# A change to a kernel

A Trainium2 kernel in raw Bass. Each change is traced through the code before it is run; then its result is given, and at the end why.

## The inputs

From the reference program:

~~~python
D_MODEL = 1024
BATCH = 1
SEQ = 128
DEPTH = 1
DEC_BATCH = 1
DEC_SEQ = 512
PAST_LEN = 128
GRID_W = 64
HEAD_DIM = 64
N_Q_HEADS = 8
N_KV_HEADS = 2
GQA_GROUP = N_Q_HEADS // N_KV_HEADS
D_ATTN = N_Q_HEADS * HEAD_DIM
D_KV = N_KV_HEADS * HEAD_DIM
RWKV_HEAD = 64
N_RWKV_HEADS = 8
D_RWKV = N_RWKV_HEADS * RWKV_HEAD
DECAY_LORA = 32
AAA_LORA = 32
GATE_LORA = 96
D_RWKV_IN = 3 * D_RWKV + 2 * DECAY_LORA + 2 * AAA_LORA + GATE_LORA
D_IN = D_ATTN + 2 * D_KV + D_RWKV_IN
D_MIX = D_ATTN + D_RWKV
RWKV_SPLITS = [D_RWKV, 2 * D_RWKV, 3 * D_RWKV, 3 * D_RWKV + 2 * DECAY_LORA, 3 * D_RWKV + 2 * DECAY_LORA + 2 * AAA_LORA]
N_GROUPS = 4
EXPERTS_PER_GROUP = 4
N_EXPERTS = N_GROUPS * EXPERTS_PER_GROUP
TOP_K_FINE = 2
D_EXPERT = 512
Q_BLOCK = 128
ROPE_THETA = 10000.0
NORM_EPS = 1e-6
GN_EPS = 64e-5
DECAY_SCALE = 0.6065306597
kernel_name = 'hymba_gqa_rwkv7_hmoe_diffusion_step'
~~~

The reference program's inputs, by name, type and shape:

~~~text
x_prompt: float32 [1, 128, 1024]
x_sample: float32 [1, 512, 1024]
cache_k: float32 [1, 1, 128, 2, 64]
cache_v: float32 [1, 1, 128, 2, 64]
state_rwkv: float32 [1, 1, 2, 8, 64, 64]
c: float32 [1, 1024]
c_ctx: float32 [1024]
w_mod: float32 [1, 1024, 6144]
b_mod: float32 [1, 6144]
norm1_g: float32 [1, 1024]
norm2_g: float32 [1, 1024]
w_in: float32 [1, 1024, 2528]
mu_shift: float32 [1, 2, 1760]
q_norm_g: float32 [1, 64]
k_norm_g: float32 [1, 64]
w0: float32 [1, 2, 512]
w_lora_up: float32 [1, 2, 32, 512]
a0: float32 [1, 2, 512]
a_lora_up: float32 [1, 2, 32, 512]
g_lora_up: float32 [1, 96, 512]
k_k: float32 [1, 512]
k_a: float32 [1, 512]
r_k: float32 [1, 8, 64]
ln_x_g: float32 [1, 512]
ln_x_b: float32 [1, 512]
w_out: float32 [1, 1024, 1024]
router_c: float32 [1, 1024, 4]
router_c_b: float32 [1, 4]
router_f: float32 [1, 1024, 16]
router_f_b: float32 [1, 16]
exp_gate: float32 [1, 16, 1024, 512]
exp_up: float32 [1, 16, 1024, 512]
exp_down: float32 [1, 16, 512, 1024]
~~~

## The kernel

This version passes the check below. Parts that the changes do not touch are left out, as marked.

~~~python
from contextlib import ExitStack
import numpy as np
import concourse.bass as bass
from concourse import mybir
F32 = mybir.dt.float32
I32 = mybir.dt.int32
ACT = mybir.ActivationFunctionType
ALU = mybir.AluOpType
AX = mybir.AxisListType
P = 128
D = 1024
KT = D // P
T_CTX, T_LAT = 128, 512
T = T_CTX + T_LAT
NTT = T // P
# ... lines 16 to 21 left out
D_RWKV = 512
NC4 = D_RWKV // P
LORA_IN = 128
GATE_LORA = 96
NET = 14
C = 64
NCH = T // C
DS = 0.6065306597
NG, EPG, NE = 4, 4, 16
FE = 512
QROWS = 32
CAPQ = (4, 3, 5, 2, 2, 4, 2, 2, 4, 3, 3, 3, 3, 4, 2, 2)
FIXED = (1, 0)
RANK_OF = (14, 15, 0, 8, 9, 1, 10, 11, 2, 4, 5, 6, 7, 3, 12, 13)
NR = sum(CAPQ) // 4
NOV = 12
SPARE_ROW = NE * T
# ... lines 39 to 44 left out
    at = 0
# ... lines 46 to 108 left out
class Chain:
    def __init__(self, eng, sem):
        self.eng, self.sem, self.n = eng, sem, 0
    def __call__(self, ins):
        self.n += 1
        ins.then_inc(self.sem, 1)
        self.eng.wait_ge(self.sem, self.n)
def build(nc, x_prompt, x_sample, cache_k, cache_v, state_rwkv, c, c_ctx, w_mod, b_mod, norm1_g, norm2_g, w_in,
# ... lines 117 to 120 left out
    with ctx:
        phase_sems = []
        def sem(name):
            one = nc.alloc_semaphore(name)
            phase_sems.append(one)
            return one
        top = [0]
        arena = ctx.enter_context(nc.sbuf_tensor("arena", [P, 53000], F32))
        ps = ctx.enter_context(nc.psum_tensor("ps", [P, 8, 512], F32))
        def view(at, *shape):
            n = int(np.prod(shape))
            assert at + n <= 53000, (at, n)
            v = arena[:, at:at + n]
            if len(shape) == 1:
                return v
            names = "abcdef"[:len(shape)]
            return v.rearrange("p (%s) -> p %s" % (" ".join(names), " ".join(names)), **dict(zip(names, shape)))
# ... lines 138 to 142 left out
        def cst(name, *shape):
            a, n = _CONST[name]
            v = const[:, a:a + n]
            if len(shape) < 2:
                return v
            names = "abcdef"[:len(shape)]
            return v.rearrange("p (%s) -> p %s" % (" ".join(names), " ".join(names)), **dict(zip(names, shape)))
# ... lines 150 to 161 left out
        LORA_AT = top[0]
        lora_w = take(D_RWKV)
        take(D_RWKV)
        lora_a = take(D_RWKV)
# ... lines 166 to 180 left out
        CB = top[0]
# ... lines 182 to 187 left out
        xg_d = nc.dram_tensor("gathered_tokens", (SPARE_ROW + P, D), F32, kind="Internal").ap()
        yg_d = nc.dram_tensor("expert_outputs", ((NR + NOV) * P, D), F32, kind="Internal").ap()
        mod_d = nc.dram_tensor("mod_scratch", (2, 4 * D), F32, kind="Internal").ap()
        MIX_SUMS_END = R + 4 * T + T + PAST + 8 * NC4 * T + 2 * NTT * D_RWKV + 24 * P + T + 120
        at = R
        xs = view(at, NTT, D); at += NTT * D
        shift1 = view(at, 2, D); gain1 = view(at + 2 * D, 2, D); at += 4 * D
        ring = view(at, 3, KT, 512); at += 3 * KT * 512
        hT = view(at, KT, T); at += KT * T
        htmp = view(at, 2, D); at += 2 * D
        raw = view(at, 2, T + 4); at += 2 * (T + 4)
        cond = view(at, 2, 2, KT); at += 4 * KT
        modrow = view(at, 2, 512); at += 1024
# ... lines 201 to 206 stand in the diff
        order1 = [(("mod", 0), 0), (("mod", 1), 1), (("mod", 2), 2), (("mod", 3), 0), (("qkv", 0), 1), (("qkv", 1), 2),
                  (("rw", 3), 0), (("rw", 0), 1), (("mod2", 0), 2), (("mod2", 1), 0), (("rw", 1), 2), (("mod2", 2), 0),
# ... lines 209 to 225 left out
        ld_const, ld_const2, ld_small, ld_ring0, ld_ring1, ld_ring2 = (
            sem(n) for n in ("ld_const", "ld_const2", "ld_small", "ld_ring0", "ld_ring1", "ld_ring2"))
# ... lines 228 to 243 left out
        at = max(at, MIX_SUMS_END)
# ... lines 245 to 247 left out
        lora_in, gate_in = rws[:, 12, :], rws[:, 13, :]
        lw_in = view(CB + NET * T + NCH * NC4 * C, T)
        ksq = view(R + NTT * D + 640, NC4, T)
        rk40 = view(LORA_AT + 3 * D_RWKV, P)
        ksq_ok, n_mm, n_ok, nstd_ok, rec_ok, tanh_ok, ones_row = (sem(n) for n in (
# ... lines 253 to 265 left out
        small = [
# ... lines 267 to 283 left out
        with nc.Block() as block:
            @block.sync
            def _(sp):
                for n, (what, slot) in enumerate(order1):
                    src, w = chunk_of(what)
                    if held_by[what]:
# ... lines 290 to 292 left out
                        elif kind == "qkv":
                            sp.wait_ge(qkv_mm, 2 * NTT)
                        elif kind == "rw":
                            sp.wait_ge(rw_mm, 2 + 4 * ((j + 1) % 4))
                        else:
                            sp.wait_ge(mod2_mm, j + 1)
                    sp.dma_start(ring[:, slot, :, 0:w], src).then_inc(ld_ring[slot], 16)
# ... lines 300 to 305 stand in the diff
                sp.wait_ge(qn_ok, 1)
# ... lines 307 to 315 left out
            @block.gpsimd
# ... lines 317 to 329 stand in the diff
                            "(j n) -> j n", n=512)).then_inc(ld_brow[g], 16)
# ... lines 331 to 336 left out
            def _(act):
# ... lines 338 to 345 left out
                def mod_copy(j):
# ... lines 347 to 349 left out
                    act.activation(modrow[:, j % 2, :], ps[:, j, :], ACT.Copy).then_inc(mod_cp, 1)
# ... lines 351 to 358 left out
                for j in range(2):
                    mod_copy(2 + j)
                    for cc in range(2):
                        act.wait_ge(bc_mm, 4 + 2 * j + cc + 1)
                        act.activation(shift1[:, cc, 512 * j:512 * (j + 1)], ps[:, 4 + 2 * j + cc, :], ACT.Copy).then_inc(bc_ok, 1)
                def h_turned(tt):
                    act.wait_ge(hT_mm, tt + 1)
                    b = 2 * (tt % 2)
                    act.activation(hT[:, :, tt * P:(tt + 1) * P],
                                   ps[:, b:b + 2, :].rearrange("p b (k t) -> p (b k) t", t=P), ACT.Copy).then_inc(hT_ok, 1)
                def q_out(tt):
                    act.wait_ge(qkv_mm, 2 * tt + 1)
                    act.activation(qk[:, tt, 0:512], ps[:, 4 + 2 * (tt % 2), :], ACT.Copy).then_inc(q_ok, 1)
# ... lines 372 to 384 left out
                def qk_turned(tt):
                    act.wait_ge(tq_mm, tt + 1)
                    if tt == 0:
                        act.activation(kT[:, T:T + PAST], ps[:, 6, P:2 * P], ACT.Copy)
# ... lines 389 to 395 stand in the diff
                    u = n % 2
# ... lines 397 to 401 left out
                    act.activation(raw[0:m, u, 1:129], ps[0:m, 2 + u, 0:T_CTX], ACT.Copy)
                    act.activation(raw[0:m, u, 130:642], ps[0:m, u, :], ACT.Copy)
                    act.activation(rws[0:m, e, 0:T_CTX], ps[0:m, 2 + u, 0:T_CTX], ACT.Copy, scale=mu_c0[0:m, e:e + 1])
                    act.activation(rws[0:m, e, T_CTX:], ps[0:m, u, :], ACT.Copy, scale=mu_c0[0:m, e:e + 1]).then_inc(raw_ok, 1)
                    if 1 <= n <= NTT:
                        qk_turned(n - 1)
                    if n in COPY_AT:
                        g = COPY_AT[n]
                        act.wait_ge(mod2_mm, 4 * g + 4)
                        act.activation(modrow[:, g, :], ps[:, 4 + g, :], ACT.Copy).then_inc(mod2_cp, 1)
                    if n == 7:
                        act.wait_ge(qn_ok, NTT)
# ... lines 414 to 421 stand in the diff
                        for c4 in range(NC4):
# ... lines 423 to 427 left out
            def _(dve):
# ... lines 429 to 446 left out
                def scaled(tt):
# ... lines 448 to 450 left out
                    dve.tensor_scalar(ssq[:, one], ssq[:, one], 1.0 / D, EPS, ALU.mult, ALU.add).then_inc(var_ok, 1)
# ... lines 452 to 473 left out
                        kv_out(tt - 2)
# ... lines 475 to 481 stand in the diff
                        ins = dve.tensor_tensor(mu_c0[0:m, lo:hi], mu_c0[0:m, lo:hi], mu[0:m, z, lo:hi], ALU.subtract)
                        ch(ins) if z == 0 or lo == 0 else ins.then_inc(mu_ready, 1)
# ... lines 484 to 486 left out
                ch(dve.tensor_reduce(hss.rearrange("p a b -> p (a b)"), sq.rearrange("p a (h d) -> p (a h) d", d=HD), AX.X, ALU.add))
# ... lines 488 to 490 left out
                def turned_heads(tt):
# ... lines 492 to 495 left out
                    ch(dve.tensor_tensor(r1, qk[:, tt, :].rearrange("p (h d) -> p h d", d=HD),
                                         hrs[:, tt, :].unsqueeze(2).to_broadcast([P, 10, HD]), ALU.mult))
                    if tt == 0:
                        for g in range(2):
                            dve.tensor_tensor(q_out[:, g], r1[:, 4 * g:4 * g + 4], gq.unsqueeze(1).to_broadcast([P, 4, HD]), ALU.mult)
                        dve.tensor_tensor(xh[:, 8:10], r1[:, 8:10], gk.unsqueeze(1).to_broadcast([P, 2, HD]), ALU.mult).then_inc(qn_ok, 1)
# ... lines 502 to 510 left out
                    for k in range(4):
                        ins = dve.tensor_tensor(o4[:, :, k, :], x4[:, :, k ^ 1, :],
# ... lines 513 to 519 left out
                for n, e in enumerate(E_ORDER):
                    m = P if e < NET - 1 else GATE_LORA
                    dve.wait_ge(raw_ok, n + 1)
                    r_, o = raw[0:m, n % 2, :], rws[0:m, e, :]
                    for k, off in ((0, 0), (1, 2)):
                        for (a, b), base in (((0, T_CTX), 0), ((T_CTX, T), T_CTX + 1)):
                            ins = dve.scalar_tensor_tensor(o[:, a:b], r_[:, base + off:base + off + b - a],
                                                           mu[0:m, k, e:e + 1], o[:, a:b], ALU.mult, ALU.add)
                            if k == 1 and a:
                                ins.then_inc(shift_ok, 1)
# ... lines 530 to 533 left out
                    if n == NTT:
                        for z in range(2):
                            dve.memset(lw_in[64 * z + 32:64 * z + 33, :], 1.0).then_inc(ones_row, 1)
# ... lines 537 to 555 left out
            def _(pe):
# ... lines 557 to 622 left out
                    mm.then_inc(n_mm, 1)
                def turn_heads(tt):
# ... lines 625 to 631 stand in the diff
                    pe.wait_ge(qn_ok, tt + 1)
                    pe.transpose(ps[:, 6, 0:P], qn[:, tt, 512:640], ident)
# ... lines 634 to 636 left out
                for n, e in enumerate(E_ORDER):
# ... lines 638 to 655 left out
                    for J in MOD2_AT.get(n, ()):
                        mod2(J)
        CHM = R + 4 * T + T + PAST
        chm = view(CHM, 2, NCH, NC4, 4, C)
        at = CHM + 8 * NC4 * T
        sigT = view(at, 2, NTT, D_RWKV)
        prob_c, probT_c = view(at, 2, 4, P), view(at + 8 * P, 2, 4, P); at += 2 * NTT * D_RWKV
        probT = view(at, 2, 2, 6, P); at += 2 * 2 * 6 * P
# ... lines 664 to 671 stand in the diff
        A_, R_, B_, K_ = range(4)
        def side_of(z, j):
# ... lines 674 to 680 stand in the diff
             "wl_mm", "sigw_ok", "al_mm", "siga_ok", "kf_ok", "cs_mm", "exps_ok", "bk_ok", "a_ok", "ops_done", "st_bo"))
        (xs_mm, cmax_ok, cexp_ok, cnorm_ok, ct_mm, ct_ok, cpv_mm, s_mm, max_ok, exp_ok, inv_ok, pt_mm, pt_ok, pv_mm, ev_ok, at_ok,
# ... lines 683 to 688 left out
        NP2 = len(PAIRS2)
# ... lines 690 to 693 left out
        def score_banks(g):
            return ps[:, 2 * g:2 * g + 2, :].rearrange("p b n -> p (b n)")[:, 0:640]
# ... lines 696 to 702 stand in the diff
            return NP2 - 1 if (i, g) == (NP2 - 1, 1) else i - 1 if g == 0 else -1
        def divisors(i):
            return probT[:, (i + 1) % 2, 0, 5] if i + 1 < NP2 else probT[:, i % 2, 1, 5]
# ... lines 706 to 712 left out
        STEPS = NCH
        NHEAD = 2 * NC4
        def chunk_at(z, s):
            f, n = (0, N_CTX) if s < N_CTX else (N_CTX, NCH - N_CTX)
# ... lines 717 to 722 left out
        def diagonal(v):
            return v.rearrange("p (b x) -> p b x", b=2)[:, :, 0:512].rearrange("p b (i j) -> p b i j", i=16)[:, :, :, 0:16]
# ... lines 725 to 736 left out
        def diag_out(act, to, banks, e0):
            return act.activation(to.rearrange("q c (p m) -> q p m c", p=2)[:, :, 4 * e0:4 * e0 + 8, :],
                                  ps[:, banks, 0:256].rearrange("q p (m c) -> q p m c", m=8), ACT.Copy, scale=-1.0)
        def solve(dve, ch, lo, hi):
            O = diagonal(Of)
            for i in range(lo, hi):
                pr = prod[:, :, 0:i, 0:i]
                column = Msf.rearrange("p (b x) -> p b x", b=2)[:, :, i:32 * i:32]
                ch(dve.tensor_tensor(pr, column.unsqueeze(2).to_broadcast([P, 2, i, i]),
                                     O[:, :, 0:i, 0:i].rearrange("p b j c -> p b c j"), ALU.mult))
                ch(dve.tensor_reduce(O[:, :, i, 0:i], pr, AX.X, ALU.add))
        MX0, MS0, OF0, PROD0 = (CB + n for n in (0, 1024, 2080, 3136))
        SOLVE_END = CB + 3648
        assert SOLVE_END <= CB + 8 * T
        Mx, Msf, Of, prod = view(MX0, 32, 32), view(MS0, 2 * 528), view(OF0, 2 * 528), view(PROD0, 2, 16, 16)
        EARLY = 11
        first_mm, first_out, ld_mask = sem("first_diag_mm"), sem("first_diag_ok"), sem("ld_mask")
        ROUND = ((0, 1, 2), (3, 4))
        PV = 6
# ... lines 756 to 773 stand in the diff
            @block.tensor
# ... lines 775 to 781 stand in the diff
                    for z in range(2):
                        r_ = slice(64 * z, 64 * z + 33)
                        pe.matmul(ps[:, 4 + 2 * (tt % 2) + z, :], lw_in[r_, tt * P:(tt + 1) * P], lora_w[r_, :], start=True, stop=True).then_inc(wl_mm, 1)
# ... lines 785 to 790 left out
                def bonus_sums(c4):
                    pe.wait_ge(rk_ok, c4 + 1)
                    if c4:
                        pe.wait_ge(bo_ok, c4)
                    for hf in range(2):
                        mm = pe.matmul(ps[:, 2 + hf, 0:T // 2], blockones, t_rk[c4 % 2][:, hf * T // 2:(hf + 1) * T // 2], start=True, stop=True)
                    mm.then_inc(bo_mm, 1)
                def spread_norm(c4):
# ... lines 799 to 801 left out
                    else:
                        pe.wait_ge(kk_ok, c4)
                    for tt in range(NTT):
                        mm = pe.matmul(ps[:, tt // 4, (tt % 4) * P:(tt % 4 + 1) * P], bsel[32 * c4:32 * c4 + 32, tt],
                                       rk40[32 * c4:32 * c4 + 32, :], start=True, stop=True)
# ... lines 807 to 821 stand in the diff
                                mm.then_inc(al_mm, 1)
                def running_sums(n, p):
                    c4, z = n // 2, 1 - n % 2
                    if n + p == 0:
                        pe.wait_ge(siga_ok, 2 * NC4)
                    else:
                        pe.wait_ge(exps_ok, 2 * n + p)
                    for i, tt in enumerate(ROUND[p]):
                        mm = pe.matmul(ps[:, 7, i * P:(i + 1) * P], sigT[:, z, tt, c4 * P:(c4 + 1) * P], upto[:, z], start=True, stop=True)
                    mm.then_inc(cs_mm, 1)
                def scores(i):
                    L, j = PAIRS2[i]
# ... lines 834 to 841 stand in the diff
                    for g in range(2):
                        pe.matmul(ps[:, 2 * g + 1, 0:PAST], group(qT, g)[:, j, tok], group(kT, g)[:, T:T + PAST],
                                  start=True, stop=True).then_inc(s_mm, 1)
                def ctx_scores(g):
                    if g == 0:
                        pe.wait_ge(exps_ok, 4 * NC4)
                    else:
                        pe.wait_ge(cexp_ok, 4)
                    for j in range(4):
                        mm = pe.matmul(ps[:, 7, j * P:(j + 1) * P], group(qT, g)[:, j, 0:P], group(kT, g)[:, 0:P], start=True, stop=True)
                    mm.then_inc(xs_mm, 1)
                def turn(i, g):
# ... lines 854 to 857 left out
                    else:
                        pe.wait_ge(siga_ok, 2 * NC4)
# ... lines 860 to 886 left out
                    spread_norm(c4)
# ... lines 888 to 910 stand in the diff
                pe.wait_ge(pt_ok, 2 * NP2)
# ... lines 912 to 915 left out
                values(NP2 - 1)
# ... lines 917 to 922 left out
            def _(act):
                def decays(k):
                    act.wait_ge(wl_mm, k + 1)
                    act.activation(sigT[:, k % 2, k // 2, :], ps[:, 4 + k % 4, :], ACT.Sigmoid).then_inc(sigw_ok, 1)
                def values_turned(tt):
                    act.wait_ge(vt_mm, tt + 1)
                    act.activation(vt[:, tt].rearrange("q p j n -> q j p n"), ps[:, tt % 2, :].rearrange("q (j p n) -> q j p n", j=NC4, p=2),
                                   ACT.Copy).then_inc(vt_ok, 1)
                def rates(c4):
                    for z in range(2):
                        act.wait_ge(al_mm, 2 * c4 + z + 1)
                        act.activation(part(z, B_, c4).rearrange("p (b c) t -> p b c t", b=2),
                                       two_banks(rate_bank(c4, z)).rearrange("p b (c t) -> p b c t", t=C), ACT.Sigmoid, bias=a0v[:, z, c4:c4 + 1]).then_inc(siga_ok, 1)
                def key_factors(c4):
                    act.wait_ge(siga_ok, 2 * c4 + 2)
# ... lines 938 to 940 left out
                def exps(n, p):
                    c4, z = n // 2, 1 - n % 2
                    act.wait_ge(cs_mm, 2 * n + p + 1)
                    if n >= 2 and p == 0:
                        act.wait_ge(ops_done, n - 1)
# ... lines 946 to 951 left out
                def ctx_exps(g):
                    act.wait_ge(cmax_ok, g + 1)
                    for j in range(4):
                        m = 32 + 4 * g + j
                        act.activation(prob_c[:, g, j], ps[:, 7, j * P:(j + 1) * P], ACT.Exp, bias=negmax[:, m:m + 1],
                                       accum_out=rsum[:, m:m + 1]).then_inc(cexp_ok, 1)
                def exponent(i, g):
# ... lines 959 to 962 left out
                    act.activation(prob[:, g], score_banks(g), ACT.Exp, bias=negmax[:, n:n + 1],
                                   accum_out=rsum[:, n:n + 1]).then_inc(exp_ok, 1)
                def turned(i, g):
# ... lines 966 to 970 left out
                    act.activation(probT[:, i % 2, g, 0:tiles].rearrange("p y t -> p (y t)"), whole(4, tiles * P), ACT.Copy).then_inc(pt_ok, 1)
# ... lines 972 to 977 left out
                for c4 in range(NC4):
                    rates(c4)
                exps(0, 0)
                exps(0, 1)
                exponent(0, 0)
                exponent(0, 1)
                key_factors(0)
                act.wait_ge(bo_ok, NC4)
                act.dma_start(bonus_d, rws[:, 8:12, :].rearrange("p a t -> p (a t)")).then_inc(st_bo, 16)
                for i in range(NP2):
                    turned(i, 0)
                    if 1 <= i < NP2 - 1:
                        exps((i + 1) // 2, (i + 1) % 2)
                    if i + 1 < NP2:
                        exponent(i + 1, 0)
                    turned(i, 1)
                    if i + 1 < NP2:
                        exponent(i + 1, 1)
                    if i in (0, 2, 4):
                        key_factors(1 + i // 2)
# ... lines 998 to 1008 stand in the diff
                attn_store(NLAT, NLAT - 1)
                act.wait_ge(cpv_mm, 1)
                act.wait_ge(st_aT[0], 32)
                act.activation(attnT[0], ps[:, 7, :].rearrange("p (j t) -> p j t", t=P), ACT.Copy).then_inc(at_ok, 1)
# ... lines 1013 to 1018 left out
            def _(dve):
# ... lines 1020 to 1024 left out
                def bonus(c4):
# ... lines 1026 to 1029 left out
                    dve.tensor_tensor(v_, two_banks(2), v_, ALU.mult).then_inc(bo_ok, 1)
                def unit_keys(c4):
                    dve.wait_ge(kkb_mm, c4 + 1)
                    dve.scalar_tensor_tensor(part(0, A_, c4), by_chunk(rws[:, 4 + c4, :]), kkv[:, c4:c4 + 1], by_chunk(whole(0)), ALU.mult, ALU.mult).then_inc(kk_ok, 1)
                def product(n, k):
# ... lines 1035 to 1037 left out
                    if k == 0:
                        dve.wait_ge(siga_ok, 2 * c4 + 2)
# ... lines 1040 to 1043 left out
                    elif k == 2:
                        dve.wait_ge(exps_ok, 2 * n + 2)
                        dve.wait_ge(bk_ok, 2 * n + 1)
                        if n:
                            dve.wait_ge(ops_done, n)
# ... lines 1049 to 1054 left out
                    elif k == 3:
                        dve.tensor_tensor(B__, B__, ei, ALU.mult)
                    elif k == 4:
                        dve.wait_ge(bk_ok, 2 * n + 2)
                        dve.tensor_tensor(K__, K__, ei, ALU.mult)
                    else:
                        dve.wait_ge(a_ok, n + 1)
                        dve.tensor_tensor(R__, R__, by_chunk(rws[:, c4, :]), ALU.mult).then_inc(ops_done, 1)
                def maximum(i, g):
# ... lines 1064 to 1069 stand in the diff
                def divided(i):
                    L, j = PAIRS2[i]
                    if j == 0 and L >= 2:
                        dve.wait_ge(st_aT[L % 2], 16 * (L // 2))
                    dve.wait_ge(pv_mm, i + 1)
                    dve.wait_ge(pt_ok, min(2 * i + 3, 2 * NP2))
                    dve.tensor_tensor(attnT[L % 2][:, j], ps[:, PV, j * P:(j + 1) * P], divisors(i), ALU.mult).then_inc(ev_ok, 1)
# ... lines 1077 to 1083 left out
                dve.wait_ge(kk_ok, NC4)
                maximum(0, 0)
                maximum(0, 1)
                for i in range(NP2):
                    product(i // 2, 3 * (i % 2))
                    inverted(i)
                    if i >= 2:
                        divided(i - 2)
                    if i + 1 < NP2:
                        maximum(i + 1, 0)
# ... lines 1094 to 1115 stand in the diff
                nc.clear_and_free_semaphores(phase_sems)
        YACC = CHM + 8 * NC4 * T
# ... lines 1118 to 1124 stand in the diff
                if zone[0] + n <= zone[1]:
                    zone[0] += n
# ... lines 1127 to 1131 left out
        Mxs = [Mx, view(YACC + 3 * NHEAD * C, 32, 32), Mx]
# ... lines 1133 to 1201 left out
        with nc.Block() as block:
            @block.sync
            def _(sp):
                assert steps_until(1, 0, 2) <= 2 and steps_until(0, 0, 4) <= 4
                assert steps_until(1, 7, NCH) <= 6 and steps_until(1, 4, 7) <= 8
                for s in range(2, STEPS):
# ... lines 1208 to 1211 left out
                    for k, done in enumerate((d1_mm, l5_mm, d2_mm)):
# ... lines 1213 to 1215 left out
                        if s in (2, 3):
                            n = k if s == 2 else 3
                            half = slice(512 * (n % 2), 512 * (n % 2) + 512)
                            sp.dma_start(gate1[:, n // 2, half], mod_d[n // 2, half].partition_broadcast(P)).then_inc(ld_g1, 16)
                        elif s in (4, 5):
# ... lines 1221 to 1225 left out
                    if s == 3:
                        sp.wait_ge(so_ok, 1)
                        for z in range(2):
# ... lines 1229 to 1235 stand in the diff
                    if s >= 2:
                        pool.wait_ge(y_mm, s - 1)
# ... lines 1238 to 1251 left out
            def _(pe):
# ... lines 1253 to 1263 left out
                def inner(s):
# ... lines 1265 to 1268 left out
                    for p in range(2):
                        for j in range(NC4):
                            h = p * NC4 + j
                            for z in range(2):
                                X = (T1 if z == 0 else T2)[g % 2]
# ... lines 1274 to 1432 left out
            def _(act):
# ... lines 1434 to 1436 left out
                def kb_out(s):
                    for z in range(2):
                        act.wait_ge(t_mm[z], s + 1)
                        act.activation(KB[s % 2][:, z].rearrange("q j n -> q (j n)"), ps[:, BSN + z, :], ACT.Copy).then_inc(kb_ok[z], 1)
                def inverse_out(s):
                    act.wait_ge(xt_mm, s + 1)
                    act.activation(XTf[s % 2].rearrange("q h n -> q (h n)"), ps[:, BINV, 0:256], ACT.Copy, scale=-1.0).then_inc(xt_ok, 1)
# ... lines 1444 to 1456 left out
                for s in range(STEPS):
                    more = s + 1 < STEPS
                    act.wait_ge(rhs_mm, s + 1)
                    act.activation(RHc.rearrange("q (p j) n -> q p (j n)", p=2), ps[:, right_banks, 0:256], ACT.Copy).then_inc(rh_ok, 1)
                    act.wait_ge(d1_mm, s + 1)
                    act.activation(all_heads(U1), ps[:, BRHS, :], ACT.Copy).then_inc(u1_ok, 1)
# ... lines 1463 to 1466 left out
                    if s == 2:
                        act.wait_ge(so_mm, 1)
                        act.activation(stage_out.rearrange("p z j n -> p (z j n)"), ps[:, BDIAG, :], ACT.Copy).then_inc(so_ok, 1)
                    act.wait_ge(d2_mm, s + 1)
                    act.activation(all_heads(rows(UV[s % 2], 0)[:, 0]), rows(ps, 0)[:, BRHS, :], ACT.Copy).then_inc(u_ok[0], 1)
                    if s == 2:
                        act.wait_ge(ms_ok, 1)
                    for z in range(2):
                        if not visited(z, s):
                            q = token_half(z, s)
                            act.wait_ge(y_mm, s + 1)
                            act.activation(out_place(rows(ytok, q)[:, chunk_at(z, s) // 2]), outs(q), ACT.Copy).then_inc(y_ok[z], 1)
# ... lines 1479 to 1481 left out
            def _(dve):
# ... lines 1483 to 1495 left out
                def masked(s, z):
                    dve.wait_ge(g_mm[z], s + 1)
                    dve.tensor_tensor(G[s % 2][:, z].rearrange("q (i y) n -> q i (y n)", y=2),
                                      ps[:, 2 * z:2 * z + 2, :].rearrange("q b (x n) -> q (b x) n", x=2),
                                      mask_s[:, z].rearrange("q y n -> q (y n)").unsqueeze(1).to_broadcast([P, NC4, 4 * C]), ALU.mult).then_inc(g_ok[z], 1)
                def z_out(s):
                    dve.wait_ge(w4_mm, s + 1)
                    dve.tensor_tensor(Zc, ps[:, BINNER, 0:256].rearrange("q (h n) -> q h n", n=32),
                                      eye32.unsqueeze(1).to_broadcast([P, NHEAD, 32]), ALU.add).then_inc(z4_ok, 1)
# ... lines 1505 to 1516 left out
                for s in range(STEPS):
# ... lines 1518 to 1534 left out
                    if more:
# ... lines 1536 to 1541 left out
                        for z in range(2):
                            by_pair = ps[:, BSN, :].rearrange("q (y j n) -> q y j n", y=2, j=NC4)[:, z]
                            dve.tensor_tensor(S1[:, z], S1[:, z] if s else by_pair,
                                              pc_all[:, z, :, chunk_at(z, s)].unsqueeze(2).to_broadcast([P, NC4, C]), ALU.mult).then_inc(s_ok[z], 1)
# ... lines 1546 to 1635 left out
        with nc.Block() as block:
            @block.sync
            def _(sp):
# ... lines 1639 to 1646 left out
                for i, dst, done in ((2, gain2, ld_m2), (1, shift2, ld_m2), (3, gate2, ld_g2b)):
                    for cc in range(2):
                        sp.dma_start(dst[:, cc, :], mod_d[cc, D * i:D * (i + 1)].partition_broadcast(P)).then_inc(done, 16)
# ... lines 1650 to 1668 left out
            def _(act):
# ... lines 1670 to 1680 left out
                for c4 in range(NC4):
                    ins = act.activation(bonus2[:, c4, :], bonus2[:, c4, :], ACT.Identity, bias=lnbv[:, c4:c4 + 1])
                ins.then_inc(bl_ok, 1)
# ... lines 1684 to 1687 left out
                def x2_turned(tt):
                    act.wait_ge(h2T_mm, 2 * tt + 1)
                    act.activation(h2T_of(tt, 0), ps[:, 6, :].rearrange("p (k t) -> p k t", t=P), ACT.Copy).then_inc(h2T_ok, 1)
                    if tt < NTT - 1:
                        act.wait_ge(h2T_mm, 2 * tt + 2)
                        act.activation(h2T_of(tt, 1), ps[:, 7, :].rearrange("p (k t) -> p k t", t=P), ACT.Copy).then_inc(h2T_ok, 1)
# ... lines 1694 to 1834 left out
            def _(dve):
# ... lines 1836 to 1867 left out
                def routing_weights():
                    dve.wait_ge(ld_cols, 64)
                    for cc in range(2):
                        ins = dve.tensor_tensor(shift_w[:, cc], router, mod_cols[:, 1, cc].unsqueeze(2).to_broadcast([P, KT, NG + NE]), ALU.mult)
                    ins.then_inc(rw_ok, 1)
                    for cc in range(2):
                        ins = dve.tensor_tensor(route_w[:, cc], router, mod_cols[:, 0, cc].unsqueeze(2).to_broadcast([P, KT, NG + NE]), ALU.mult)
                    ins.then_inc(rw_ok, 1)
                def base_row():
                    dve.wait_ge(base_mm, 1)
                    both = ps[:, 1, 160:160 + 2 * KT * (NG + NE)].rearrange("p (c k n) -> p c n k", c=2, k=KT)
                    for cc in range(2):
                        ins = dve.tensor_reduce(base[:, cc], both[:, cc], AX.X, ALU.add)
                    ch(ins)
                    ch(dve.tensor_tensor(base, base, rbias.unsqueeze(1).to_broadcast([P, 2, NG + NE]), ALU.add))
                def residual(tt, halves=(0, 1)):
# ... lines 1884 to 1888 left out
                    for half in halves:
# ... lines 1890 to 1892 left out
                        ins = dve.tensor_tensor(xs2[:, tt, cols], xs2[:, tt, cols], h2[tt][:, cols], ALU.add)
                        if half or tt == NTT - 1:
                            ins.then_inc(x2_ok if half else x2a_ok, 1)
                def scale_of(tt):
# ... lines 1897 to 1901 left out
                    dve.tensor_scalar(ssq[:, tt:tt + 1], ssq[:, tt:tt + 1], 1.0 / D, EPS, ALU.mult, ALU.add).then_inc(v2_ok, 1)
# ... lines 1903 to 1918 left out
                def choose(b, t0, t1):
                    n, ts = t1 - t0, slice(t0, t1)
                    dve.wait_ge(lg_mm, t1)
                    for tt in range(t0, t1):
                        ins = dve.scalar_tensor_tensor(logits[:, tt], ps[:, (0, 0, 1, 1, 0)[tt], tt * 32:tt * 32 + NG + NE], rstd[:, tt:tt + 1],
# ... lines 1924 to 1936 left out
                    for r, hot in ((0, hot1), (1, hot2)):
                        ins = dve.tensor_tensor(E12[:, r, ts].rearrange("p t (g e) -> p t g e", g=NG),
# ... lines 1939 to 2027 left out
        with nc.Block() as block:
# ... lines 2029 to 2065 left out
            def _(pe):
# ... lines 2067 to 2113 left out
                with pe.If(more > 0):
                    for one in (o_gm, o_um, o_ym):
                        pe.nop().then_inc(one, 1)
                    pe.wait_ge(yo_a, NR)
                    pe.wait_ge(yo_v, NR)
# ... lines 2119 to 2145 left out
            def _(act):
# ... lines 2147 to 2149 left out
                def x_out(r):
                    act.wait_ge(xgT_mm, r + 1)
                    act.activation(xgT, ps[:, XT0:XT0 + 2, :].rearrange("p b (k t) -> p (b k) t", t=P), ACT.Copy).then_inc(xgT_ok, 1)
                def h_out(r):
                    act.wait_ge(hT6_mm, r + 1)
                    act.activation(hidT, ps[:, HT, :].rearrange("p (k t) -> p k t", t=P), ACT.Copy).then_inc(hT6_ok, 1)
                def y_out(r):
# ... lines 2157 to 2159 left out
                    act.activation(yo[:, 0:512], ps[:, Y0, :], ACT.Copy).then_inc(yo_a, 1)
                    act.wait_ge(yo_a, r + 1)
                    act.wait_ge(yo_v, r + 1)
                    act.dma_start(yg_d[r * P:(r + 1) * P, :], yo).then_inc(y_st, 16)
# ... lines 2164 to 2178 left out
                act.wait_ge(y_st, 16 * NR)
                act.wait_ge(over_ok, 1)
                more = n_over(act)
                with act.If(more > 0):
                    with act.Fori(0, NOV) as j:
                        with act.If(j < more):
                            row = act.value_load(over_i[0:1, bass.ds(j + 1 + NOV, 1)], min_val=0, max_val=SPARE_ROW)
                            act.dma_start(xg[0], xg_d[bass.ds(row, P), :]).then_inc(o_rows, 16)
# ... lines 2187 to 2353 left out
~~~

## The check

Each version is built for the chip and then run in the instruction-level simulator with its race detector on. The run must end, and the outputs must be finite and agree with the reference within bounds. A version can fail by a data race, a semaphore race, a deadlock, NaN or inf, wrong values, a read of memory that it has not written, or a refusal by the build. The simulator fills memory that was never written with NaN and refuses most reads of bytes that still belong to an earlier tile.

## Change 1, to the kernel above

~~~diff
--- before.py
+++ after.py
@@ -201,6 +201,13 @@
         brow2 = view(at, 2, 512); at += 1024
         junk = htmp
         kcache = view(at, P); at += P
+        ztile = view(LORA_AT + D_RWKV, 512)
+        z_set, z_done = sem("ztile_set"), nc.alloc_semaphore("zero_done")
+        ZERO_BEHIND = {6: range(0, 7), 7: (7,), 8: (8,), 9: (9,), 10: (10,)}
+        ZERO_LATE = range(11, NE)
+        def zero_region(sp, e):
+            sp.dma_start(xg_d[e * T:(e + 1) * T, :].rearrange("(p b) (h n) -> p (b h) n", p=P, n=512),
+                         ztile.unsqueeze(1).to_broadcast([P, 2 * NTT, 512])).then_inc(z_done, 16)
         MOD1, NMOD2, NRW = 4, 8, 4
         E_ORDER = [12, 13] + list(range(12))
         MOD2_AT = {3: (0,), 5: (1,), 7: (2,), 9: (3,), 10: (4,), 11: (5,), 12: (6, 7)}
@@ -300,6 +307,10 @@
                     for tt in TOKENS_AFTER.get(n, ()):
                         src_x = x_prompt[0] if tt == 0 else x_sample[0, (tt - 1) * P:tt * P, :]
                         sp.dma_start(xs[:, tt, :], src_x).then_inc(ld_x[tt], 16)
+                    if n == 6:
+                        sp.wait_ge(z_set, 1)
+                    for e in ZERO_BEHIND.get(n, ()):
+                        zero_region(sp, e)
                     if n == 5:
                         sp.dma_start(const[:, EARLY_CONST:], consts[:, EARLY_CONST:NCONST]).then_inc(ld_const2, 16)
                 sp.wait_ge(kv_ok, NTT)
@@ -317,13 +328,15 @@
             def _(pool):
                 pool.memset(cond32, 0.0).then_inc(cond_zero, 1)
                 pool.memset(raw, 0.0).then_inc(raw_zero, 1)
+                pool.memset(ztile, 0.0).then_inc(z_set, 1)
                 pool.wait_ge(h_ok, 1)
                 for dst, src in small:
                     pool.dma_start(dst, src, allow_slow_non_contiguous=True).then_inc(ld_small, 16)
                 for z in range(2):
                     pool.dma_start(lora_w[64 * z:64 * z + 32, :], w_lora_up[0, z]).then_inc(ld_small, 16)
                     pool.dma_start(lora_w[64 * z + 32:64 * z + 33, :], w0[0, z].unsqueeze(0)).then_inc(ld_small, 16)
-                    pool.dma_start(lora_a[64 + 32 * z:96 + 32 * z, :], a_lora_up[0, z]).then_inc(ld_small, 16)
+                    for g in range(2):
+                        pool.dma_start(lora_a[64 * g + 32 * z:64 * g + 32 * z + 32, :], a_lora_up[0, z]).then_inc(ld_small, 16)
                 for g in range(2):
                     for cc in range(2):
                         pool.dma_start(brow2[4 * cc:4 * cc + 4, g, :], b_mod[0, 2048 * (1 + g):2048 * (2 + g)].rearrange(
@@ -389,7 +402,7 @@
                     act.activation(kT[:, tt * P:(tt + 1) * P], ps[:, 6, 0:P], ACT.Copy)
                     act.activation(qT[:, :, tt * P:(tt + 1) * P], ps[:, 7, :].rearrange("p (j t) -> p j t", t=P),
                                    ACT.Copy).then_inc(tq_ok, 1)
-                act.wait_ge(ld_small, 16 * (len(small) + 6))
+                act.wait_ge(ld_small, 16 * (len(small) + 8))
                 act.wait_ge(raw_zero, 1)
                 for n, e in enumerate(E_ORDER):
                     m = P if e < NET - 1 else GATE_LORA
@@ -414,8 +427,9 @@
                         act.wait_ge(shift_ok, 2)
                         act.activation(gate_in[0:GATE_LORA, :], gate_in[0:GATE_LORA, :], ACT.Sigmoid)
                         for z in range(2):
-                            ins = act.activation(lw_in[64 * z:64 * z + 32, :], lora_in[32 * z:32 * z + 32, :], ACT.Tanh)
-                        ins.then_inc(tanh_ok, 1)
+                            act.activation(lw_in[64 * z:64 * z + 32, :], lora_in[32 * z:32 * z + 32, :], ACT.Tanh).then_inc(tanh_ok, 1)
+                        act.wait_ge(tanh_ok, 2)
+                        act.activation(lora_in[0:64, :], lora_in[64:128, :], ACT.Copy).then_inc(tanh_ok, 1)
                     if n == 10:
                         act.wait_ge(shift_ok, 10)
                         act.wait_ge(tq_mm, NTT)
@@ -475,7 +489,7 @@
                 kv_out(NTT - 2)
                 kv_out(NTT - 1)
                 dve.wait_ge(ld_const2, 16)
-                dve.wait_ge(ld_small, 16 * (len(small) + 6))
+                dve.wait_ge(ld_small, 16 * (len(small) + 8))
                 ch(dve.memset(mu_c0, 1.0))
                 for z in range(2):
                     for m, lo, hi in ((P, 0, NET - 1), (GATE_LORA, NET - 1, NET)):
@@ -625,7 +639,7 @@
                     if tt == 0:
                         pe.wait_ge(q_ok, NTT)
                         pe.wait_ge(kv_ok, NTT)
-                        pe.wait_ge(ld_small, 16 * (len(small) + 6))
+                        pe.wait_ge(ld_small, 16 * (len(small) + 8))
                         pe.transpose(ps[:, 6, P:2 * P], kcache, ident)
                     else:
                         pe.wait_ge(tq_ok, tt)
@@ -664,8 +678,7 @@
         t_ei = [view(at, T), lw_in]; at += T
         t_rk = [t_ei[0], probT.rearrange("p a g y t -> p (a g y t)")[:, 0:T]]
         negmax, rsum, rinv = view(at, 40), view(at + 40, 40), view(at + 80, 40); at += 120
-        zrow = view(53000 - D, D)
-        assert at <= 53000 - D, at
+        assert at <= 53000, at
         vt = view(CB + NET * T, NTT, 2, NC4, C)
         attnT = [view(_CONST["rope_c"][0], 4, P), rws[:, 12, 0:4 * P].rearrange("p (j t) -> p j t", t=P)]
         prob = view(LORA_AT, 2, 640)
@@ -674,7 +687,6 @@
             return z ^ (j % 2)
         def place_of(z, k, j):
             return 5 - k if side_of(z, j) and k >= B_ else k
-        z_set, z_done = sem("zrow_set"), nc.alloc_semaphore("zero_done")
         (rk_ok, vt_mm, vt_ok, bo_mm, bo_ok, kkb_mm, kk_ok, wl_mm, sigw_ok,
          al_mm, siga_ok, kf_ok, cs_mm, exps_ok, bk_ok, a_ok, ops_done, st_bo) = (sem(n) for n in (
              "rk_ok", "vt_mm", "vt_ok", "bo_mm", "bo_ok", "kkb_mm", "kk_ok",
@@ -696,7 +708,7 @@
         def two_banks(b, m=P):
             return ps[0:m, b:b + 2, 0:T // 2]
         def rate_bank(c4, z):
-            return 4 - 4 * (c4 % 2) + 2 * z
+            return 4 * (c4 % 2) + 2 * z
         def whole(b, n=T):
             return ps[:, b:b + 2, :].rearrange("p b n -> p (b n)")[:, 0:n]
         def divisors_with(i, g):
@@ -756,18 +768,16 @@
         with nc.Block() as block:
             @block.sync
             def _(sp):
-                sp.wait_ge(z_set, 1)
-                for e in range(NE):
-                    sp.dma_start(xg_d[e * T:(e + 1) * T, :].rearrange("(b p) n -> p b n", p=P),
-                                 zrow.unsqueeze(1).to_broadcast([P, NTT, D])).then_inc(z_done, 16)
-                sp.dma_start(xg_d[SPARE_ROW:, :], zrow).then_inc(z_done, 16)
-                sp.dma_start(yg_d[NR * P:, :].rearrange("(b p) n -> p b n", p=P),
-                             zrow.unsqueeze(1).to_broadcast([P, NOV, D])).then_inc(z_done, 16)
+                for e in ZERO_LATE:
+                    zero_region(sp, e)
+                sp.dma_start(xg_d[SPARE_ROW:, :].rearrange("p (h n) -> p h n", n=512), ztile.unsqueeze(1).to_broadcast([P, 2, 512])).then_inc(z_done, 16)
+                sp.dma_start(yg_d[NR * P:, :].rearrange("(p b) (h n) -> p (b h) n", p=P, n=512),
+                             ztile.unsqueeze(1).to_broadcast([P, 2 * NOV, 512])).then_inc(z_done, 16)
+                sp.wait_ge(z_done, 16 * (NE + 2))
             @block.gpsimd
             def _(pool):
                 for u in range(2):
                     pool.wait_ge(st_row[u], 32)
-                pool.memset(zrow, 0.0).then_inc(z_set, 1)
                 pool.wait_ge(kkb_mm, NC4)
                 pool.dma_start(mask_s.rearrange("p z a n -> p (z a n)"), consts[:, NCONST:]).then_inc(ld_mask, 16)
                 pool.wait_ge(ld_mask, 16)
@@ -775,7 +785,7 @@
             def _(pe):
                 def decay_logits(tt):
                     if tt == 0:
-                        pe.wait_ge(tanh_ok, 1)
+                        pe.wait_ge(tanh_ok, 3)
                         pe.wait_ge(ones_row, 2)
                     if tt >= 2:
                         pe.wait_ge(sigw_ok, 2 * tt - 2)
@@ -807,15 +817,15 @@
                     mm.then_inc(kkb_mm, 1)
                 def rate_logits(c4):
                     if c4 == 0:
-                        pe.wait_ge(sigw_ok, 2 * NTT)
-                    elif c4 == 1:
                         pe.wait_ge(kk_ok, NC4)
                         pe.wait_ge(bo_ok, NC4)
+                    elif c4 == 1:
+                        pe.wait_ge(sigw_ok, 2 * NTT)
                     else:
                         pe.wait_ge(siga_ok, 2 * c4 - 2)
                     for hf in range(2):
                         for z in range(2):
-                            r_ = slice(64 + 32 * z, 96 + 32 * z)
+                            r_ = slice(64 * hf + 32 * z, 64 * hf + 32 * z + 32)
                             mm = pe.matmul(ps[:, rate_bank(c4, z) + hf, 0:T // 2], lora_a[r_, c4 * P:(c4 + 1) * P],
                                            lora_in[r_, hf * T // 2:(hf + 1) * T // 2], start=True, stop=True)
                             if hf == 1:
@@ -834,8 +844,7 @@
                     if i:
                         pe.wait_ge(exp_ok, 2 * i)
                     else:
-                        pe.wait_ge(kk_ok, NC4)
-                        pe.wait_ge(bo_ok, NC4)
+                        pe.wait_ge(siga_ok, 2 * NC4 - 2)
                     tok = slice((L + 1) * P, (L + 2) * P)
                     for g in range(2):
                         pe.matmul(ps[:, 2 * g, :], group(qT, g)[:, j, tok], group(kT, g)[:, P:T], start=True, stop=True)
@@ -888,23 +897,23 @@
                 decay_logits(4)
                 for c4 in range(NC4):
                     rate_logits(c4)
+                scores(0)
                 running_sums(0, 0)
-                scores(0)
                 running_sums(0, 1)
                 for i in range(NP2):
                     turn(i, 0)
                     if i + 1 < NP2:
                         scores(i + 1)
                     turn(i, 1)
-                    if i < NP2 - 2:
-                        running_sums(1 + i // 2, i % 2)
-                    else:
-                        ctx_scores(i - (NP2 - 2))
                     if i == NP2 - 1:
                         pe.wait_ge(ops_done, 2 * NC4)
                         pe.wait_ge(exp_ok, 2 * NP2)
                         for n in range(4):
                             diag_blocks(pe, n, (n - n % 2, n - n % 2 + 1), n % 2).then_inc(first_mm, 1)
+                    if i < NP2 - 2:
+                        running_sums(1 + i // 2, i % 2)
+                    else:
+                        ctx_scores(i - (NP2 - 2))
                     if i:
                         values(i - 1)
                 pe.wait_ge(cnorm_ok, 1)
@@ -998,11 +1007,12 @@
                     if i in (5, 9, 13):
                         act.wait_ge(ev_ok, i - 1)
                         attn_store(i // 4, i // 4 - 1)
-                    if i >= NP2 - 2:
-                        ctx_exps(i - (NP2 - 2))
+                    if i == NP2 - 2:
+                        ctx_exps(0)
                 for n in range(0, 4, 2):
                     act.wait_ge(first_mm, n + 2)
                     diag_out(act, Mx, slice(n, n + 2), n).then_inc(first_out, 1)
+                ctx_exps(1)
                 act.wait_ge(ct_mm, 1)
                 act.activation(probT_c.rearrange("p g j t -> p g (j t)"), ps[:, 4:6, :], ACT.Copy).then_inc(ct_ok, 1)
                 act.wait_ge(ev_ok, NP2)
@@ -1064,6 +1074,10 @@
                     n = 2 * i + g
                     dve.wait_ge(s_mm, n + 1)
                     dve.tensor_reduce(negmax[:, n:n + 1], score_banks(g), AX.X, ALU.max, negate=True).then_inc(max_ok, 1)
+                def ctx_maximum(g):
+                    dve.wait_ge(xs_mm, g + 1)
+                    dve.tensor_reduce(negmax[:, 32 + 4 * g:36 + 4 * g], ps[:, 7, :].rearrange("p (j t) -> p j t", t=P), AX.X, ALU.max,
+                                      negate=True).then_inc(cmax_ok, 1)
                 def inverted(i):
                     dve.wait_ge(exp_ok, 2 * i + 2)
                     dve.reciprocal(rinv[:, 2 * i:2 * i + 2], rsum[:, 2 * i:2 * i + 2]).then_inc(inv_ok, 1)
@@ -1094,22 +1108,22 @@
                         maximum(i + 1, 1)
                     product(i // 2, 3 * (i % 2) + 1)
                     product(i // 2, 3 * (i % 2) + 2)
-                    if i >= NP2 - 2:
-                        g = i - (NP2 - 2)
-                        m4 = negmax[:, 32 + 4 * g:36 + 4 * g]
-                        dve.wait_ge(xs_mm, g + 1)
-                        dve.tensor_reduce(m4, ps[:, 7, :].rearrange("p (j t) -> p j t", t=P), AX.X, ALU.max, negate=True).then_inc(cmax_ok, 1)
-                divided(NP2 - 2)
+                    if i == NP2 - 2:
+                        ctx_maximum(0)
+                ch(dve.memset(Of, 0.0))
+                ch(dve.tensor_copy(diagonal(Of), cst("eye16", 16, 16).unsqueeze(1).to_broadcast([P, 2, 16, 16])))
+                ctx_maximum(1)
+                dve.wait_ge(first_out, 2)
+                ch(dve.transpose(Msf[:, 0:1024], Mx.rearrange("p c m -> p (c m)")))
+                solve(dve, ch, 1, 5)
                 dve.wait_ge(cexp_ok, 8)
                 ch(dve.reciprocal(rinv[:, 32:40], rsum[:, 32:40]))
                 dve.tensor_tensor(prob_c.rearrange("p g j t -> p (g j) t"), prob_c.rearrange("p g j t -> p (g j) t"),
                                   rinv[:, 32:40].unsqueeze(2).to_broadcast([P, 8, P]), ALU.mult).then_inc(cnorm_ok, 1)
-                ch(dve.memset(Of, 0.0))
-                ch(dve.tensor_copy(diagonal(Of), cst("eye16", 16, 16).unsqueeze(1).to_broadcast([P, 2, 16, 16])))
+                divided(NP2 - 2)
+                solve(dve, ch, 5, 8)
                 divided(NP2 - 1)
-                dve.wait_ge(first_out, 2)
-                ch(dve.transpose(Msf[:, 0:1024], Mx.rearrange("p c m -> p (c m)")))
-                solve(dve, ch, 1, EARLY)
+                solve(dve, ch, 8, EARLY)
         with nc.Block() as block:
             @block.gpsimd
             def _(pool):
@@ -1118,7 +1132,7 @@
         yacc = view(YACC, NCH, NC4, C)
         ytok = view(YACC, NTT, NHEAD, C)
         zones = [[SOLVE_END, CB + 13 * T], [CB + NET * T + NCH * NC4 * C, R], [R, CHM],
-                 [YACC + NCH * NC4 * C, 53000 - D], [LORA_AT, LORA_AT + 4 * D_RWKV]]
+                 [YACC + NCH * NC4 * C, 53000], [LORA_AT, LORA_AT + 4 * D_RWKV]]
         def place_tile(*shape):
             n = int(np.prod(shape))
             for zone in zones:
@@ -1229,7 +1243,6 @@
                             for p in range(2):
                                 sp.dma_start(new_state[0, 0, z].rearrange("(j p) v k -> p v j k", p=2)[p], rows(stage_out[:, z], p)).then_inc(st_state, 16)
                 sp.wait_ge(st_state, 64)
-                sp.wait_ge(z_done, 16 * (NE + 2))
             @block.gpsimd
             def _(pool):
                 for s in range(STEPS):
~~~

### Trace

1. The diff, hunk by hunk.
- Layout: new `ztile` (512 floats at `LORA_AT + D_RWKV`), `z_set`, `z_done`, `ZERO_BEHIND`, `ZERO_LATE`, `zero_region`.
- Sync, phase 1: wait `z_set` at n == 6, then zeroing DMAs for e = 0..10.
- Pool: memset of `ztile`; `lora_a` loaded twice (rows 0..63 and 64..127). `ld_small` waits go from +6 to +8 on Act, DVE and PE.
- Act: each tanh increments `tanh_ok`; a copy `lora_in[64:128]` to `lora_in[0:64]` is added.
- `zrow` removed; its old semaphore lines removed.
- `rate_bank` now 4*(c4%2)+2z; the rate waits change; `r_` depends on hf.
- Sync, phase 2: e = 11..15, the spare rows, `yg_d`, then a `z_done` wait.
- Pool, phase 2: the `zrow` memset removed.
- `scores(0)` moves ahead of `running_sums(0, 0)` and waits on `siga_ok`. Diagonal blocks go before `ctx_scores(1)`.
- Act: `ctx_exps(1)` after `diag_out`. DVE: `ctx_maximum`, solve split in three. Zone 4 widened by D; the phase 3 `z_done` wait removed.

2. `ld_small` count. Per z the pool issues `lora_w` weights, `lora_w` bias and two `lora_a` loads: 4, times 2 is 8. `len(small) + 8` at all three waits agrees, and each wait is for the full total.

3. Zero DMA shape. `xg_d[e*T:(e+1)*T]` is 640 rows by 1024, seen as 128 x 10 x 512. `ztile.unsqueeze(1).to_broadcast([P, 10, 512])` matches, since 2*NTT = 10. Spare: 128 x 2 x 512. `yg_d` tail: NOV*128 rows, 128 x 24 x 512. A repeated source is allowed. `z_done` receives 11 + 5 + 2 = 18 increments of 16, which is 16*(NE+2). `ztile` is written by the pool before the first read through `z_set`.

4. Tanh and the copy. Both tanh read `lora_in[0:64]`; the copy overwrites those rows after `act.wait_ge(tanh_ok, 2)`. Source rows 64..127 are ready by `shift_ok, 2`, which covers e = 12 and 13. The PE waits for 3, the full count, before `decay_logits(0)`, and rate logits follow on the same queue. Closed.

5. Rate matmuls. For hf = 0 rows are 32z..32z+31, for hf = 1 rows 64+32z..95+32z; `lora_a` and `lora_in` use the same slice, so both start at 0, 32, 64 or 96. Each (z, hf) has its own bank: c4 = 0 uses banks 0..3, c4 = 1 uses 4..7. The row tiles of one c4 therefore never share a bank, as the Trainium skill's PSUM page demands. c4 = 0 waits for the unit keys and bonuses on banks 0..3; c4 = 1 waits `sigw_ok, 10` for decays on banks 4..7. c4 = 2 waits `siga_ok, 2`, c4 = 3 waits 4. Closed.

6. `scores(0)` uses banks 0..3, last held by c4 = 2. `siga_ok` 6 includes rates(2), both z. Banks 4..7 of c4 = 3 are released to `running_sums(0, 0)` and to `turn` by `siga_ok, 8`. Closed.

7. `ztile` after phase 1. Which other names cover LORA_AT+512..LORA_AT+1023? `lora_w` takes 0..511, an unnamed `take(D_RWKV)` holds 512..1023, `lora_a` holds 1024..1535. But phase 2 has `prob = view(LORA_AT, 2, 640)`, which is 1280 floats: `prob[:, 0]` is 0..639 and `prob[:, 1]` is 640..1279. So `prob[:, 0]` covers `ztile` columns 0..127 and `prob[:, 1]` covers columns 128..511. Every byte of `ztile` is overwritten by the first pair of exponents.

8. Does anything hold the exponent until the zero DMAs have read `ztile`? Writer: Act, `act.activation(prob[:, g], score_banks(g), ACT.Exp, ...)`, called as `exponent(0, 0)` and `exponent(0, 1)` after the rates and `exps(0, ...)`. Its inputs come from `s_mm` and `max_ok`, from PE and DVE. Readers: sync, phase 2, `for e in ZERO_LATE: zero_region(sp, e)`, then the spare and `yg_d` transfers, all with source `ztile`. The only printed wait on `z_done` is sync's own `sp.wait_ge(z_done, 16 * (NE + 2))`, at the end of that queue in the same block. It orders these reads with the next block, not with Act inside this one.

9. Could the left-out lines of `exponent` (four lines) or the Act lines before the rates carry a `z_done` wait? The diff does not touch them. Before it, the source was `zrow` at `53000 - D`, away from `prob`, and all of `z_done` was awaited in phase 3; no printed line gives Act a `z_done` wait. The verdict rests on the printed waits.

10. Timing agrees. Five late regions are 5 x 2.62 MB, the spare 0.5 MB and `yg_d` 6.3 MB: about 20 MB, some 50 µs or more at the rates the Trainium skill's DMA page gives, plus anything of the eleven phase 1 regions (28.8 MB) still in flight. The attention exponent needs decays, rates and a few hundred columns of scores. Overlap is likely, and in any case unordered.

11. `prob` against the other two: `lora_w` and `lora_a` reads end before `exponent(0, ...)`, since Act has passed `wl_mm` and `al_mm` in all decays and rates. That overlap is closed; only `ztile` stays open.

12. End of phase 2. PE at i = 15: diagonal blocks wait `ops_done, 8` and `exp_ok, 32`, both from work ahead of the moved waits. Act then does `diag_out`; `ctx_scores(1)` needs `cexp_ok, 4` from `ctx_exps(0)` at i = 14. DVE: `ctx_maximum(1)` needs `xs_mm, 2`, Act's `ctx_exps(1)` follows, `cexp_ok, 8` releases the normalisation, then `divided(14)` needs `pv_mm, 15` from `values(14)`. `values(15)` comes after `cnorm_ok`, `divided(15)` after that. No cycle. Bank 7 is rewritten only after `cexp_ok, 4`.

13. Zone 4 to 53000: no `zrow` remains there, and the closing `z_done` wait in phase 2 ends all zeroing before phase 3 begins. Closed.

14. Weighing. The counts, banks and reordered tail hold. One fault stands: sync's zeroing DMAs read `ztile` while Act's `prob` writes the same SBUF bytes, with no semaphore between. It is unordered on every schedule, so the race detector should meet it before any value is compared; its value effect would be softmax numbers in rows meant to be zero. The forecast is a data race at `exponent(0, 0)`.

Verdict before the run: it fails with a data race (chance of passing: 6 in 100).

### Result

The version failed with a data race.

~~~text
RaceCondition: Single-core race (core 0)
WRITE(arena) without proper synchronization with prior op READ(arena) that updates zero_done to 256, but this WRITE only waited on zero_done >= 176. The prior op is SDMA packets on HWDGE queue of SP (qSPDynamicHW) engines 0,1,2,3,4,5,6,7,8,9,10,11,12,13,14,15 (#45 on engine 0).
Prior Instruction I-1262 :  SP DMACopy out=[dt.float32@gathered_tokens_set+9830400:[[512, 1280], [1, 1], [1, 512]]] in=[dt.float32@arena_set+3511:[[53000, 128], [0, 10], [1, 512]]] queue=qSPDynamicHW mode=Copy oob_is_err=True cce_op=AluOpType.bypass single_packet=False ant_dge_precooked=False  update:S[zero_done]+=16
Current Instruction I-2183 : ACT Activation wait:S[max_ok]>=1 out=[dt.float32@arena_set+2999:[[53000, 128], [1, 640]], dt.float32@arena_set+51737:[[53000, 128], [1, 1]]] in=[dt.float32@ps_set:[[4096, 128], [1, 640]], dt.float32@arena_set+51697:[[53000, 128], [1, 1]], 1, 0] func=ActivationFunctionType.Exp  update:S[exp_ok]++1
~~~

## Trying a fix

Steps 7 and 8 found this fault. Source 3511 is `ztile` at LORA_AT + 512, and 9830400 is region 15 of `ZERO_LATE`; its 256 is 16 regions. Act's write at 2999 is `prob[:, 0]`, known to follow only 176, the eleven phase 1 regions. The late transfers need a source outside `prob`.

~~~diff
--- before.py
+++ after.py
@@ -206,7 +206,7 @@
         ZERO_BEHIND = {6: range(0, 7), 7: (7,), 8: (8,), 9: (9,), 10: (10,)}
         ZERO_LATE = range(11, NE)
-        def zero_region(sp, e):
+        def zero_region(sp, e, zeros=ztile):
             sp.dma_start(xg_d[e * T:(e + 1) * T, :].rearrange("(p b) (h n) -> p (b h) n", p=P, n=512),
-                         ztile.unsqueeze(1).to_broadcast([P, 2 * NTT, 512])).then_inc(z_done, 16)
+                         zeros.unsqueeze(1).to_broadcast([P, 2 * NTT, 512])).then_inc(z_done, 16)
         MOD1, NMOD2, NRW = 4, 8, 4
         E_ORDER = [12, 13] + list(range(12))
@@ -679,5 +679,6 @@
         t_rk = [t_ei[0], probT.rearrange("p a g y t -> p (a g y t)")[:, 0:T]]
         negmax, rsum, rinv = view(at, 40), view(at + 40, 40), view(at + 80, 40); at += 120
-        assert at <= 53000, at
+        zlate = view(53000 - 512, 512)
+        assert at <= 53000 - 512, at
         vt = view(CB + NET * T, NTT, 2, NC4, C)
         attnT = [view(_CONST["rope_c"][0], 4, P), rws[:, 12, 0:4 * P].rearrange("p (j t) -> p j t", t=P)]
@@ -769,9 +770,10 @@
             @block.sync
             def _(sp):
+                sp.wait_ge(z_set, 2)
                 for e in ZERO_LATE:
-                    zero_region(sp, e)
-                sp.dma_start(xg_d[SPARE_ROW:, :].rearrange("p (h n) -> p h n", n=512), ztile.unsqueeze(1).to_broadcast([P, 2, 512])).then_inc(z_done, 16)
+                    zero_region(sp, e, zlate)
+                sp.dma_start(xg_d[SPARE_ROW:, :].rearrange("p (h n) -> p h n", n=512), zlate.unsqueeze(1).to_broadcast([P, 2, 512])).then_inc(z_done, 16)
                 sp.dma_start(yg_d[NR * P:, :].rearrange("(p b) (h n) -> p (b h) n", p=P, n=512),
-                             ztile.unsqueeze(1).to_broadcast([P, 2 * NOV, 512])).then_inc(z_done, 16)
+                             zlate.unsqueeze(1).to_broadcast([P, 2 * NOV, 512])).then_inc(z_done, 16)
                 sp.wait_ge(z_done, 16 * (NE + 2))
             @block.gpsimd
@@ -779,4 +781,5 @@
                 for u in range(2):
                     pool.wait_ge(st_row[u], 32)
+                pool.memset(zlate, 0.0).then_inc(z_set, 1)
                 pool.wait_ge(kkb_mm, NC4)
                 pool.dma_start(mask_s.rearrange("p z a n -> p (z a n)"), consts[:, NCONST:]).then_inc(ld_mask, 16)
~~~

All seven phase 2 transfers now read `zlate` at 52488, which lies inside the old `zrow` and is filled at the same place in the pool's queue. `rsum` at 51737 puts the end of the phase 2 layout at 51817, so it fits. `z_set` reaches 2, and the final `z_done` wait protects the widened zone. The message's 176 covers the earlier reads of `ztile`. A remaining risk is another fault hidden behind this one, in the reordered banks or tail. Chance of passing: 83 in 100.

The patched version failed with a data race.

~~~text
RaceCondition: Single-core race (core 0)
WRITE(arena) without proper synchronization with prior op READ(arena) which is DVE instruction #287, but this WRITE is only synchronized with DVE instructions through #281.
Prior Instruction I-2752 : DVE TensorTensor wait:S[a_ok]>=8 out=[dt.float32@arena_set+23217:[[53000, 128], [1024, 10], [1, 64]]] in=[dt.float32@arena_set+23217:[[53000, 128], [1024, 10], [1, 64]], dt.float32@arena_set+8177:[[53000, 128], [1, 640]]] op=AluOpType.mult  update:S[ops_done]++1
Current Instruction I-2753 : DVE Memset out=[dt.float32@arena_set+8337:[[53000, 128], [1, 1056]]] mode=Const constant=0  update:S[dve2]++1
~~~

### A second try, on top of the first

The `zlate` patch removed the first race; another that it hid now shows. I-2752 is DVE's last `product` step, reading `rws[:, 3, :]`, 640 floats from 8177. So CB is 6257 and `Of` starts at 6257 + 2080 = 8337, inside that row. I-2753, `ch(dve.memset(Of, 0.0))`, follows with no wait: it is ordered only through #281, and the read is #287. Formerly `divided(NP2 - 2)`, the `cexp_ok` wait and a chained reciprocal stood between them. The change moved the memset directly behind the products, and at i = 15 no `ctx_maximum` intervenes. Queue order does not supply completion. The memset must wait for `ops_done` 2 * NC4, which that eighth last step raises. Waiting there also protects the later writes to `Msf` and `prod` in the same rows.

~~~diff
--- before.py
+++ after.py
@@ -1114,4 +1114,5 @@
                     if i == NP2 - 2:
                         ctx_maximum(0)
+                dve.wait_ge(ops_done, 2 * NC4)
                 ch(dve.memset(Of, 0.0))
                 ch(dve.tensor_copy(diagonal(Of), cst("eye16", 16, 16).unsqueeze(1).to_broadcast([P, 2, 16, 16])))
~~~

`ops_done` is raised once by each of the eight groups of products, all ahead of this wait on DVE, so 8 is reached without help from later work and no deadlock arises. It covers #287 and the DVE reads before it. The `Mx` writes already follow `ops_done` through PE and `first_mm`. The moved normalisation and split solve keep their own waits and chain; left-out waits there, and anything in the next phase, remain the risk. Chance of passing: 81 in 100.

The patched version passed the check.

The run confirms the patched version in the simulator; it was not run on a chip. Both faults are cured: the late zero transfers have a source of their own, and the memset waits for the last product. It keeps 512 floats from the other buffers during phase 2, and the late transfers now wait for the pool's `st_row` waits. "also protects the later writes to `Msf` and `prod`" adds nothing: `first_out` already orders those behind `ops_done`. Nor does `prod` lie in the row that the message names: it starts at 6257 + 3136 = 9393, and `rws[:, 3, :]` ends at 8816.

## Why change 1 failed

Two rules decide it. The check's message for the first race carries one: a write over a DMA's source must be ordered after that DMA's reads. The Trainium skill's page "Trainium Architecture — The Big Picture" agrees that unsynced concurrent access to the same memory is a real hazard. Before the change the source was `zrow` at the top of the arena, away from `prob`, so the attention needed no wait on it. On a chip softmax values can be copied into rows meant to be zero; whether an output shows it is not run.

The second: queue order on DVE does not tell that an earlier compute instruction has finished, so the check asks that a write over its operand be ordered behind its completion, by a wait on it or on a later compute instruction of that engine, or by an explicit drain. Whether a chip would write over this operand too early was not tried. Before the change the chained reciprocal ahead of the memset gave that wait, since its count comes after the products on DVE. The first race stopped the check before this one could show.

The trace in hindsight. The forecast was right. Steps 7 and 8 decided it, with the true cause and the right pair of accesses.

Step 14 says that the "reordered tail hold"; step 12 checked it for cycles and for bank 7, not for SBUF overlaps. A second race stood there, between the last product's read of `rws` and the moved memset of `Of`; the run of the first try named it, and the patched version waits for `ops_done` there.

Step 10 allowed phase 1 regions "still in flight"; the message shows that the write was already ordered after all eleven. Step 9 rested on the printed waits: the result settles that nothing left out orders Act's write after region 15.

To carry over. When a DMA source buffer is moved into space that a later phase reuses under another name, compare the address ranges and look for what orders the overwriting engine behind the DMA's reads, such as a wait on the DMA's full count that this engine makes itself, or that it is ordered behind through other semaphores. A wait on the issuing queue at the end of the block does not order that engine's writes inside the block. When instructions are reordered on one engine, also check which wait stood between a read and the next write to the same bytes.
